# A change to a kernel

A Trainium2 kernel in Tile. Each change is traced through the code before it is run; then its result is given, and at the end why.

## The inputs

From the reference program:

~~~python
D_MODEL = 1024
BATCH = 1
SEQ = 2048
DEPTH = 1
DEC_BATCH = 8
DEC_SEQ = 8
PAST_LEN = 16384
PAGE_SIZE = 128
N_MIXERS = 4
NH = 4
GROUP_WIDTH = D_MODEL // N_MIXERS
HEAD_DIM = GROUP_WIDTH // NH
MIX_WIDTH = N_MIXERS * GROUP_WIDTH
D_FF = 4 * D_MODEL
EPS = 1e-6
RWKV_R_W = 32
RWKV_R_A = 32
RWKV_R_G = 64
RWKV_GN_EPS = 64e-5
GLA_R = 16
GLA_CHUNK = 16
GLA_GATE_NORM = 16.0
DN_CONV = 4
DN_CHUNK = 64
SSM_STATE = 128
SSM_GROUPS = 2
SSM_CONV = 4
SSM_CHUNK = 64
SSM_XBC = GROUP_WIDTH + 2 * SSM_GROUPS * SSM_STATE
RWKV_SIZES = (GROUP_WIDTH, GROUP_WIDTH, GROUP_WIDTH, RWKV_R_W, RWKV_R_A, RWKV_R_G)
GLA_SIZES = (GROUP_WIDTH, GROUP_WIDTH, GROUP_WIDTH, GROUP_WIDTH, GLA_R)
DN_SIZES = (3 * GROUP_WIDTH, GROUP_WIDTH, NH, NH)
SSM_SIZES = (GROUP_WIDTH, SSM_XBC, NH)
RWKV_COLS = sum(RWKV_SIZES)
GLA_COLS = sum(GLA_SIZES)
DN_COLS = sum(DN_SIZES)
SSM_COLS = sum(SSM_SIZES)
IN_SIZES = (RWKV_COLS, GLA_COLS, DN_COLS, SSM_COLS)
P_TOTAL = sum(IN_SIZES)
F32 = jnp.float32
~~~

The reference program's inputs, by name, type and shape:

~~~text
x_prompt: float32 [1, 2048, 1024]
x_sample: float32 [8, 8, 1024]
state_rwkv_shift: float32 [1, 8, 896]
state_rwkv_wkv: float32 [1, 8, 4, 64, 64]
state_gla: float32 [1, 8, 4, 64, 64]
state_dn_conv: float32 [1, 8, 3, 768]
state_dn: float32 [1, 8, 4, 64, 64]
state_ssm_conv: float32 [1, 8, 3, 768]
state_ssm: float32 [1, 8, 4, 64, 128]
c_prompt: float32 [1, 1024]
c_sample: float32 [8, 1024]
ada_w: float32 [1, 1024, 6144]
ada_b: float32 [1, 6144]
norm1_w: float32 [1, 1024]
norm2_w: float32 [1, 1024]
w_in: float32 [1, 1024, 3996]
w_out: float32 [1, 1024, 1024]
w_up: float32 [1, 1024, 4096]
w_down: float32 [1, 4096, 1024]
rwkv_mu: float32 [1, 896]
rwkv_w0: float32 [1, 256]
rwkv_w2: float32 [1, 32, 256]
rwkv_a0: float32 [1, 256]
rwkv_a2: float32 [1, 32, 256]
rwkv_g2: float32 [1, 64, 256]
rwkv_k_k: float32 [1, 256]
rwkv_k_a: float32 [1, 256]
rwkv_r_k: float32 [1, 256]
rwkv_ln_w: float32 [1, 256]
rwkv_ln_b: float32 [1, 256]
gla_gk_w2: float32 [1, 16, 256]
gla_gk_b: float32 [1, 256]
gla_norm_w: float32 [1, 256]
dn_conv_w: float32 [1, 4, 768]
dn_A_log: float32 [1, 4]
dn_dt_bias: float32 [1, 4]
dn_norm_w: float32 [1, 256]
ssm_conv_w: float32 [1, 4, 768]
ssm_conv_b: float32 [1, 768]
ssm_dt_bias: float32 [1, 4]
ssm_A_log: float32 [1, 4]
ssm_D: float32 [1, 4]
ssm_norm_w: float32 [1, 256]
final_norm_w: float32 [1024]
~~~

## The kernel

This version passes the check below. Parts that the changes do not touch are left out, as marked.

~~~python
import math
from contextlib import ExitStack
import numpy as np
import concourse.bass as bass
import concourse.tile as tile
from concourse import mybir
F32 = mybir.dt.float32
F32R = mybir.dt.float32r
U8 = mybir.dt.uint8
AF = mybir.ActivationFunctionType
ALU = mybir.AluOpType
AX = mybir.AxisListType
D = 1024
KT = 8
T_P = 2048
T_S = 64
NT = T_P + T_S
# ... lines 18 to 21 left out
F_BLOCKS = [[(0, 352)], [(352, 360)], [(712, 350), (1062, 350)], [(1412, 350), (1762, 350)]]
AW = 360
AUX_T = 2
WR, WH, WL = 4, 3, 3
A_SLOTS = [[("a0", "a1") if (i > 0) == (q > 0) else ("a2", "a3") for q in range(len(p))] for i, p in enumerate(A_PASSES)]
PCOLS = {"ada_b": 0, "norm1": 48, "norm2": 56, "final": 64}
NPP = 72
class Dense:
    def __init__(self, es, tc, io):
        self.tc, self.nc, self.io = tc, tc.nc, io
        nc = self.nc
        self.const = es.enter_context(tc.tile_pool(name="const", bufs=1))
        self.wp = es.enter_context(tc.tile_pool(name="wpool", bufs=1))
        self.ps = es.enter_context(tc.tile_pool(name="dps", bufs=DPS, space=bass.MemoryType.PSUM))
        self.dram = es.enter_context(tc.tile_pool(name="dram", bufs=1, space=bass.MemoryType.DRAM))
        self.uid = self.lo_i = self.mod_i = 0
        self.held = self.aux = self.w_dma = self.xalloc = None
        self.a_rstd = {}
        nc.scalar.preload_act_table_set("exp_and_others")
        c = self.const
        self.ident = c.tile([128, 128], F32, name="ident")
        nc.sync.dma_start(self.ident, io["c_ident"])
        self.ones = c.tile([128, 128], F32, name="ones")
        nc.vector.memset(self.ones, 1.0)
        self.pp = c.tile([128, NPP], F32, name="pp")
        nc.sync.dma_start(self.pp, io["pp"])
        self.biases = {}
        self.x2 = self.dram.tile([128, KT, NT], F32, name="x2d")
# ... lines 50 to 64 left out
    def psum(self, tag="d"):
        if self.aux is None:
            return self.ps.tile([128, 512], F32, tag="d", name=self.n("psd"))
        pool, bufs = (self.ps, DPS) if tag == "d" else (self.aux, dict(t=AUX_T, e=5 - AUX_T)[tag])
        return pool.tile([128, 512], F32, tag=tag, name=self.n("ps" + tag), bufs=bufs)
    def d2(self, tag="d2", bufs=None):
        return self.sb.tile([128, self.W], F32, tag=tag, name=self.n(tag), bufs=bufs or self.temps)
    def act(self, tags, w, bufs=1):
        return [self.sb.tile([128, KT, w], F32R, tag=tag, name=self.n(tag), bufs=bufs) for tag in tags]
    def wload(self, src):
        nc, out = self.nc, []
        for h in range(2):
            raw = self.wp.tile([128, 512], F32, tag="wr", name=self.n("wr"), bufs=WR)
            hi = self.wp.tile([128, 512], F32R, tag="wh", name=self.n("wh"), bufs=WH)
            lo = self.wp.tile([128, 512], F32R, tag="wl", name=self.n("wl"), bufs=WL)
            self.w_dma = nc.sync.dma_start(raw, src[:, h * 512 : h * 512 + 512]).ins.name
            nc.scalar.copy(hi, raw)
            self.lo_i += 1
            self.lo_eng[self.lo_i % len(self.lo_eng)].tensor_tensor(out=lo, in0=raw, in1=hi.bitcast(F32), op=ALU.subtract)
# ... lines 84 to 88 left out
    def mm3(self, ps, w, ks, first=True, last=True, **kw):
        nc = self.nc
        whi, wlo = w
        for i, (xh, xl) in enumerate(ks):
# ... lines 93 to 103 left out
    def ada(self, raw, halves, psum, tmp):
        nc, c = self.nc, self.const
        self.ada_raw, self.ada_halves, self.ada_psum, self.ada_tiles = raw, halves, psum, []
        cT = tmp[:, 0:256].rearrange("p (k b) -> p k b", b=32)
# ... lines 108 to 110 left out
        sg = tmp[:, 256:328].rearrange("p (k b) -> p k b", b=9)
# ... lines 112 to 115 left out
        self.fold4 = tmp[:, 328:337]
# ... lines 117 to 125 left out
    def ada_part(self, i):
        nc = self.nc
        g, k = (1, 0, 2, 3, 4, 5)[i // 8], i % 8
        raw = self.ada_raw()
        for h in range(2):
            d = nc.sync.dma_start(raw[h], self.io["ada_w"][g, k][:, h * 512 : h * 512 + 512])
            if self.w_dma:
                self.after_w(d)
        self.ada_tiles.append(raw)
# ... lines 135 to 138 left out
        for k, w in enumerate(self.ada_tiles):
# ... lines 140 to 155 left out
    def rstd_bc(self, s, n):
# ... lines 157 to 159 left out
        blocks = [(j, min(bw, n - j * bw)) for j in range(nb)]
        ps = self.psum("t")
        c = self.sb.tile([128, 4], F32, tag="rsc", name=self.n("rsc"), bufs=2)
        for j, m in blocks:
# ... lines 164 to 170 left out
        for j, m in blocks:
            nc.tensor.matmul(ps[:, j * bw : j * bw + m], lhsT=c[:m, j : j + 1].to_broadcast([m, 128]),
                             rhs=self.ident[:m, :m], start=True, stop=True)
        r = self.d2("rstd", 2)
        nc.scalar.copy(r[:, :n], ps[:, :n])
        return r
    def pow(self, ap, ex, p0=0):
        e = self.bias(ex)[p0 : p0 + ap.shape[0]]
        self.nc.gpsimd.tensor_tensor(out=ap, in0=ap, in1=e.to_broadcast(list(ap.shape)), op=ALU.pow)
# ... lines 180 to 185 left out
    def sumsq(self, s, x, first):
# ... lines 187 to 189 left out
        else:
            q = self.d2()[:, : x.shape[1]]
# ... lines 192 to 197 left out
    def modulate(self, src, r, A, shb, t0, n, hi, lo):
        nc = self.nc
        ns = self.split_cols(t0, n)
        for k in range(KT):
            x = self.xload(src, k, t0, n)
            t = self.d2()
# ... lines 204 to 206 left out
            if self.mod_eng() is nc.gpsimd:
# ... lines 208 to 211 left out
                nc.scalar.activation(hi[:, k, ns:n], t[:, ns:n], AF.Identity, bias=sh)
                nc.vector.scalar_tensor_tensor(out=lo[:, k, ns:n], in0=t[:, ns:n], scalar=sh,
                                               in1=hi[:, k, ns:n].bitcast(F32), op0=ALU.add, op1=ALU.subtract)
            if ns:
                xs = x[:, :ns]
                nc.vector.tensor_tensor(out=xs, in0=xs, in1=r[:, :ns], op=ALU.mult)
                nc.vector.tensor_tensor(out=self.b8(xs), in0=self.b8(xs), in1=self.m8(A[:, k, 1:9]), op=ALU.mult)
                nc.vector.tensor_tensor(out=self.b8(xs), in0=self.b8(xs), in1=self.m8(self.mod[:, shb + k, 1:9]), op=ALU.add)
                nc.scalar.copy(hi[:, k, :ns], xs)
                nc.vector.tensor_tensor(out=lo[:, k, :ns], in0=xs, in1=hi[:, k, :ns].bitcast(F32), op=ALU.subtract)
    def hold(self, tile):
        self.held = []
        for k in range(KT):
            self.held.append(tile(k))
            self.xget(self.held[k], self.io["xT"], k, *A_PASSES[0][0])
    def xget(self, t, src, k, t0, n):
        self.nc.sync.dma_start(t[:, :n], src[:, k, t0 : t0 + n])
    def xload(self, src, k, t0, n):
        if t0 == 0 and self.held is not None:
            return self.held[k]
        t = self.d2("xp", self.xs) if self.xalloc is None else self.xalloc()
        self.xget(t, src, k, t0, n)
        return t
    def stage_A(self, i, store, between):
        nc = self.nc
        acts = []
        for q, (t0, n) in enumerate(A_PASSES[i]):
            hi, lo = self.act(A_SLOTS[i][q], n)
            if (t0, n) not in self.a_rstd:
                self.norm_A(t0, n)
            self.modulate(self.io["xT"], self.a_rstd[t0, n], self.A1, 0, t0, n, hi, lo)
            acts.append((t0, n, hi, lo))
            self.held = None
        for j, ct in enumerate([31] + list(range(31))):
            between(j)
            if i + 1 < len(A_PASSES) and j in (16, 22)[: len(A_PASSES[i + 1])]:
                self.norm_A(*A_PASSES[i + 1][j == 22])
            for (t0, n, _, _), ps in zip(acts, self.project(self.io["w_in"][ct], [(n, hi, lo) for _, n, hi, lo in acts])):
                o = self.d2("uo", 2)
                nc.scalar.copy(o[:, :n], ps)
                store(ct, t0, n, o)
    def norm_A(self, t0, n):
        s = self.d2("ssum", 2)
        for k in range(KT):
            self.sumsq(s[:, :n], self.xload(self.io["xT"], k, t0, n)[:, :n], k == 0)
        self.a_rstd[t0, n] = self.rstd_bc(s, n)
    def gated_add(self, dst, ps, base, ct, ns, n):
        nc = self.nc
        nc.vector.scalar_tensor_tensor(out=dst[:, ns:n], in0=ps[:, ns:n], scalar=self.mod[:, base + ct, 0:1], in1=dst[:, ns:n],
                                       op0=ALU.mult, op1=ALU.add)
        if ns:
# ... lines 263 to 273 stand in the diff
                    ps = self.psum("t")
                    for k in range(4):
                        if k % 2 == 0:
                            yc = yload(t0 + j, m, q * 2 + k // 2)
                        nc.tensor.transpose(ps[:, k * m : k * m + m], yc[:m, k % 2 * 128 : k % 2 * 128 + 128], self.ident[:m, :m])
                    p3 = ps[:, : 4 * m].rearrange("p (k m) -> p k m", m=m)
# ... lines 280 to 286 stand in the diff
                self.gated_add(x, ps, 16, ct, self.split_cols(t0, n), n)
                nc.sync.dma_start(self.x2[:, ct, t0 : t0 + n], x[:, :n])
                self.sumsq(s[:, :n], x[:, :n], ct == 0)
            rs.append((s, n))
        return rs
    def F_mod(self, bi, rs, htags, hbufs=1):
        hs = []
        for (t0, n), r in zip(F_BLOCKS[bi], [self.rstd_bc(s[:, :n], n) for s, n in rs]):
            hi, lo = self.act(htags, n, hbufs)
            self.modulate(self.x2, r, self.A2, 24, t0, n, hi, lo)
            hs.append((n, hi, lo))
        return hs
    def split(self, hi, lo, x):
        nc = self.nc
        nc.scalar.copy(hi, x)
        self.lo_i += 1
        self.lo_eng[self.lo_i % len(self.lo_eng)].tensor_tensor(out=lo, in0=x, in1=hi.bitcast(F32), op=ALU.subtract)
    def forms_x(self, bi, rs, slot):
        nc = self.nc
        (ta, n), (tb, _) = F_BLOCKS[bi]
        ra, rb = [self.rstd_bc(s[:, :n], n) for s, n in rs]
        out = [tuple(slot(2 * i + j).bitcast(F32R).rearrange("p (k n) -> p k n", k=4) for j in range(2)) for i in range(7)]
        for k in range(4):
            q = {}
            for name, kk, t0, r in (("11", k, ta, ra), ("12", k, tb, rb), ("22", k + 4, tb, rb), ("21", k + 4, ta, ra)):
                x = self.xload(self.x2, kk, t0, n)
                t = self.d2()[:, :n]
                nc.vector.scalar_tensor_tensor(out=t, in0=x[:, :n], scalar=self.A2[:, kk, 0:1], in1=r[:, :n], op0=ALU.mult, op1=ALU.mult)
                nc.scalar.activation(t, t, AF.Identity, bias=self.mod[:, 24 + kk, 0:1])
                q[name] = t
            sub = lambda a, b, eng: (lambda o: (eng.tensor_tensor(out=o, in0=a, in1=b, op=ALU.subtract), o)[1])(self.d2()[:, :n])
            put = lambda i, x: self.split(out[i][0][:, k], out[i][1][:, k], x)
            put(0, q["11"])
            t1 = sub(q["12"], q["11"], nc.vector)
            t2 = sub(q["22"], t1, nc.vector)
            put(1, t2)
            put(2, q["21"])
            put(3, sub(q["22"], q["12"], nc.gpsimd))
            put(4, t1)
            put(5, sub(q["21"], t2, nc.gpsimd))
            put(6, q["22"])
        return out
    def forms_w(self, srcs, wide):
        nc = self.nc
        raw = []
        for src in srcs:
            for h in range(2):
                t = self.wp.tile([128, 512], F32, tag="wr", name=self.n("wr"), bufs=WR)
                nc.sync.dma_start(t[:, :wide], src[:, h * wide : h * wide + wide])
                raw.append(t[:, :wide])
        a11, a12, a21, a22 = raw
# ... lines 338 to 341 left out
        def parts(x):
            hi = self.wp.tile([128, 512], F32R, tag="wh", name=self.n("wh"), bufs=WH)[:, :wide]
# ... lines 344 to 346 left out
        yield parts(a11)
        s1 = comb(a21, a22, ALU.add)
        s2 = comb(s1, a11, ALU.subtract)
        yield parts(s2)
        yield parts(a12)
        yield parts(comb(a11, a21, ALU.subtract))
        yield parts(s1)
        yield parts(a22)
        yield parts(comb(a12, s2, ALU.subtract))
    def quad(self, srcs, wide, blocks, read):
        ps = {}
        for i, w in enumerate(self.forms_w(srcs, wide)):
            bank, first = (0, 1, 0, 1, 2, 1, 2)[i], i in (0, 1, 4)
            for b, n, xs in blocks:
                if first:
                    ps[b, bank] = self.psum("de"[b])[:, :n]
                p = ps[b, bank]
                hi, lo = xs[i]
                self.mm3(p, w, [(hi[:, k], lo[:, k]) for k in range(wide // 128)], first, True, skip_group_check=True)
                read(b, i, p)
    def up_quad(self, pair, blocks, tmp, out):
        nc = self.nc
        held = {}
        def read(b, i, p):
            n = p.shape[1]
            t = lambda tag: tmp(b, tag)[:, :n]
            if i == 0:
                s = held[b, "s"] = t("s")
                nc.scalar.copy(s, p)
                return
            if i in (1, 3):
                u = held[b, i] = t("u" if i == 1 else "v")
                nc.vector.tensor_tensor(out=u, in0=p, in1=held[b, "s"], op=ALU.add)
                return
            r = t("r")
            if i == 2:
                nc.scalar.activation(r, p, AF.Relu)
            else:
                nc.vector.tensor_tensor(out=r, in0=p, in1=held[b, {4: 3, 5: "s", 6: 1}[i]], op=ALU.add)
                nc.scalar.activation(r, r, AF.Relu)
            nc.scalar.activation(r, r, AF.Square)
            row, col = {2: (0, 0), 4: (1, 1), 5: (1, 0), 6: (0, 1)}[i]
            out(2 * pair + row, 2 * b + col, r)
        self.quad([self.io["w_up"][2 * pair + i] for i in range(2)], 512, blocks, read)
    def F_up(self, bi, hs, ftile, cc):
        nc = self.nc
        tiles = F_BLOCKS[bi]
        b0 = tiles[0][0]
        f = []
        for j in range(4):
            fh, fl = ftile(j)
            for (t0, n), ps in zip(tiles, self.project(self.io["w_up"][cc * 4 + j], hs)):
                o = t0 - b0
                r = self.d2()
                nc.scalar.activation(r[:, :n], ps, AF.Relu)
                nc.scalar.activation(r[:, :n], r[:, :n], AF.Square)
                nc.scalar.copy(fh[:, o : o + n], r[:, :n])
# ... lines 404 to 415 stand in the diff
    def F_down2(self, tiles, f, acc, cc):
        for c2 in range(4):
            w = self.wload(self.io["w_down"][cc, c2])
            for ci in range(2):
                ct = c2 * 2 + ci
                for i, (o, n) in enumerate(tiles):
                    ps = self.psum("de"[i % 2])[:, :n]
                    self.mm3(ps, w[ci], [(fh[:, o : o + n], fl[:, o : o + n]) for fh, fl in f])
                    self.gated_add(acc[ct][:, o : o + n], ps, 40, ct, 0, n)
    def F_end2(self, acc, t0, o, n):
        nc = self.nc
        s = self.d2("ssum", 2)
        for ct in range(KT):
            self.sumsq(s[:, :n], acc[ct][:, o : o + n], ct == 0)
        r = self.rstd_bc(s, n)
        tail = t0 + n == NT
        for ct in range(KT):
            a = acc[ct][:, o : o + n]
            if tail and ct in (2, 5):
                nc.scalar.activation(a, a, AF.Copy, scale=self.P("final", ct))
                nc.gpsimd.tensor_tensor(out=a, in0=a, in1=r[:, :n], op=ALU.mult)
            else:
                nc.vector.scalar_tensor_tensor(out=a, in0=a, scalar=self.P("final", ct), in1=r[:, :n], op0=ALU.mult, op1=ALU.mult)
            nc.sync.dma_start(self.io["yT"][:, ct, t0 : t0 + n], a)
    def F_down(self, bi, f, acc, cc, one=None):
        tiles = F_BLOCKS[bi]
        b0 = tiles[0][0]
        for c2 in range(4):
            w = self.wload(self.io["w_down"][cc, c2])
            for ci in range(2):
                ct = c2 * 2 + ci
                for t0, n in tiles if one is None else [one]:
                    o = t0 - b0
                    ps = self.psum()[:, :n]
                    self.mm3(ps, w[ci], [(fh[:, o : o + n], fl[:, o : o + n]) for fh, fl in f])
                    self.gated_add(acc[:, ct, o : o + n], ps, 40, ct, self.split_cols(t0, n), n)
    def F_acc(self, bi, acc):
        tiles = F_BLOCKS[bi]
        b0, n_all = tiles[0][0], sum(n for _, n in tiles)
        self.nc.sync.dma_start(acc, self.x2[:, :, b0 : b0 + n_all])
    def F_end(self, bi, acc, one=None):
        nc = self.nc
        tiles = F_BLOCKS[bi]
        b0 = tiles[0][0]
        for t0, n in tiles if one is None else [one]:
            o = t0 - b0
            s = self.d2("ssum", 2)
            for ct in range(KT):
                self.sumsq(s[:, :n], acc[:, ct, o : o + n], ct == 0)
            r = self.rstd_bc(s, n)
            tail = t0 + n == NT
            for ct in range(KT):
                a = acc[:, ct, o : o + n]
                if tail and ct in (2, 5):
                    nc.scalar.activation(a, a, AF.Copy, scale=self.P("final", ct))
                    nc.gpsimd.tensor_tensor(out=a, in0=a, in1=r[:, :n], op=ALU.mult)
                else:
                    nc.vector.scalar_tensor_tensor(out=a, in0=a, scalar=self.P("final", ct), in1=r[:, :n], op0=ALU.mult, op1=ALU.mult)
                if ct % 4 == 3 or tail:
                    c = ct if tail else ct - 3
                    nc.sync.dma_start(self.io["yT"][:, c : ct + 1, t0 : t0 + n], acc[:, c : ct + 1, o : o + n])
# ... lines 477 to 487 left out
class Slots:
    def __init__(self, pool):
        self.pool, self.lane = pool, "2"
# ... lines 491 to 495 left out
    def tile(self, shape, dt, tag, name, bufs=1):
        tag = self.tag(tag)
        return self.pool.tile(shape, dt, tag=tag, name=name, bufs=BUFS.get(tag, bufs))
class Mix:
    def __init__(self, K, es, pcols, const):
        self.K, self.tc, self.nc, self.io = K, K.tc, K.nc, K.io
        nc = self.nc
        self.pc = pcols
        self.sb = Slots(es.enter_context(self.tc.tile_pool(name="mix", bufs=1)))
        self.ps = es.enter_context(self.tc.tile_pool(name="mps", bufs=1, space=bass.MemoryType.PSUM))
        self.const = c = const
        self.mp = c.tile([128, pcols["_n"]], F32, name="mp")
        self.nb = c.tile([128, 2, 256], F32, name="nb")
        self.lw = c.tile([128, 256], F32, name="lw")
        self.mk = c.tile([128, 192], F32, name="mk")
        self.x0 = c.tile([128, 256], F32, name="x0")
        self.hm = self.mk[:, 0:2]
        self.m_incl = self.mk[:, 64:128]
        self.m_strict = self.mk[:, 128:192]
# ... lines 515 to 532 left out
    def solve(self, NB, tag, blk=32, merge=True):
# ... lines 534 to 540 left out
        tmp = self.sb.tile([128, 8, 32], F32, tag="Xt", name=self.n("Xt"), bufs=1)
        nc.vector.tensor_copy(X, self.v3(self.x0, 32))
        for j in range(31, 0, -1):
# ... lines 544 to 548 left out
            nc.vector.tensor_tensor(out=tmp[:, :n, :w], in0=X[:, a:hi, j : j + 1].to_broadcast([128, n, w]),
                                    in1=MM[:, j, lo:j].unsqueeze(1).to_broadcast([128, n, w]), op=ALU.mult)
            nc.vector.tensor_tensor(out=X[:, a:hi, lo:j], in0=X[:, a:hi, lo:j], in1=tmp[:, :n, :w], op=ALU.add)
# ... lines 552 to 578 left out
    def init(self):
        nc, c = self.nc, self.const
        for t, src in ((self.mp, self.io["mp"]), (self.mk, self.io["c_masks"]), (self.lw, self.io["lw"]), (self.nb, self.io["nb"][:, 0:2]),
                       (self.x0, self.io["c_x0"])):
# ... lines 583 to 639 left out
    def gates(self, od):
# ... lines 641 to 668 left out
        for tt in range(2):
# ... lines 670 to 673 left out
            pl = self.psum()
            nc.tensor.matmul(pl, lhsT=self.m_seg, rhs=r.rearrange("p k h i -> p (k h i)"), start=True, stop=True)
            Lt = L[:, tt].rearrange("p k x -> p (k x)")
            nc.scalar.activation(Lt, pl, AF.Exp)
# ... lines 678 to 698 left out
    def conv_silu(self, uload, ct, hi, wb, bias, t0, outs):
# ... lines 700 to 708 left out
        for q in range(2):
            w = lambda i: self.cw[:, wb + q * 4 + i : wb + q * 4 + i + 1]
            if bias is None:
# ... lines 712 to 735 left out
    def gdn(self, uload, yout, t0, od=None, gt=None):
# ... lines 737 to 751 left out
        for i, src in enumerate((qT, kT)):
# ... lines 753 to 781 left out
        for p, (qo, ko) in enumerate(((0, 64), (192, 128))):
# ... lines 783 to 787 left out
        for hh in range(2):
            hr = 64 * hh
            ps = self.psum()
            for tt in range(2):
                for pr in range(2):
                    x = (tt * 2 + pr) * 128
                    for j, src in enumerate((kT, qT)):
# ... lines 795 to 802 left out
            qs = slice(hh * 4, hh * 4 + 4)
# ... lines 804 to 845 left out
    def head_norm(self, yN, R, nt, d, sc, eps, eps_ap, wi, z):
# ... lines 847 to 854 left out
        if eps_ap is None:
# ... lines 856 to 861 left out
        if z is not None:
            nc.gpsimd.tensor_tensor(out=yN, in0=yN, in1=z, op=ALU.mult)
    def ssd(self, uload, yout, t0, od=None, gt=None):
# ... lines 865 to 888 left out
        x4 = xD.rearrange("p t (h d) -> p t h d", d=64)
        nc.gpsimd.tensor_tensor(out=x4, in0=x4, in1=D4, op=ALU.mult)
# ... lines 891 to 909 left out
        py = self.psum()
# ... lines 911 to 940 left out
    def gla(self, uload, yout, t0, od=None, gt=None):
# ... lines 942 to 959 left out
        for i, x in enumerate((q, k, v)):
# ... lines 961 to 1020 left out
        for hh in range(2):
            hs = slice(64 * hh, 64 * hh + 64)
# ... lines 1023 to 1051 left out
        for p in range(2):
            pv = self.psum()
            rows = slice(64 * p, 64 * p + 64)
# ... lines 1055 to 1081 left out
    def rwkv_init(self):
# ... lines 1083 to 1089 left out
        nc.vector.tensor_scalar(out=h[:, 2:4], in0=P("a0", 0, 2), scalar1=0.5, scalar2=None, op0=ALU.mult)
# ... lines 1091 to 1139 left out
    def rwkv(self, uload, yout, t0, od=None, gt=None):
# ... lines 1141 to 1212 left out
        W4 = Wx.rearrange("p (a two) b -> p a two b", two=2)
        Wi4, r4, kh4, k24 = self.v3(Wi, 128), q4(r), q4(kh), q4(k2)
        for par, dst in enumerate(first(AR)):
# ... lines 1216 to 1218 left out
        for par, dst in enumerate(first(KB)):
# ... lines 1220 to 1232 left out
        for p in range(2):
            o, b = 64 * p, 64 * (1 - p)
            ca = 64 * (1 - p)
            for hh in range(2):
# ... lines 1237 to 1244 left out
                qs = slice(hh * 4, hh * 4 + 4)
# ... lines 1246 to 1260 left out
        self.gn_fold(128, 2, [(slice(0, 64), VP[0:64, :, 0]), (slice(64, 128), VP[64:128, :, 1])], bonus, gN, gc)
# ... lines 1262 to 1308 left out
    def group_norm(self, yN, R, nt, gN, c, src=None, sq=None):
# ... lines 1310 to 1313 left out
        y0 = y4 if src is None else self.v3(src, 64)
        sq = (self.t() if sq is None else sq)[0:R, : nt * 256].rearrange("p (a b) -> p a b", b=64)
# ... lines 1316 to 1339 left out
    def s_inter(self, st, act, slots):
# ... lines 1341 to 1343 left out
        for pr in range(2):
            for b in range(8):
                for hh in range(2):
                    hs = slice(64 * hh, 64 * hh + 64)
# ... lines 1348 to 1360 left out
    def rwkv_s(self, uload):
# ... lines 1362 to 1438 left out
        for hh in range(2):
            hs = slice(64 * hh, 64 * hh + 64)
# ... lines 1441 to 1444 left out
            qs = slice(hh * 2, hh * 2 + 2)
# ... lines 1446 to 1475 left out
        for pr in range(2):
            py = self.psum()
            for hh in range(2):
                hd = pr * 2 + hh
                vx = self.s_expand(VP[:, hd * 64 : hd * 64 + 64], slice(0, 128))
# ... lines 1481 to 1486 left out
        self.gn_fold(64, 1, [(slice(0, 64), VP[0:64].unsqueeze(1))], ns[0:64, 0:4], gN[0:64, 0:1], gc)
        self.group_norm(yN, 64, 1, gN[0:64, 0:1], gc)
        self.s_yout(yN, 0)
    def gates_s(self, od):
# ... lines 1491 to 1513 left out
        pl = self.psum()
        nc.tensor.matmul(pl, lhsT=self.m8_seg, rhs=r.rearrange("p k i -> p (k i)"), start=True, stop=True)
        Lf = L.rearrange("p k x -> p (k x)")
        nc.scalar.activation(Lf, pl, AF.Exp)
# ... lines 1518 to 1538 left out
    def conv_silu_s(self, uload, ct, hi, wb, bias, init):
# ... lines 1540 to 1543 left out
        for q in range(2):
# ... lines 1545 to 1548 left out
            if bias is None:
# ... lines 1550 to 1568 left out
    def gdn_s(self, uload, gt):
# ... lines 1570 to 1613 left out
        for hh in range(2):
            hs = slice(64 * hh, 64 * hh + 64)
            ps = self.psum()
            for pr in range(2):
                for j, src in enumerate((kT[hs, pr, 0:64], qT[hs, pr])):
# ... lines 1619 to 1622 left out
            qs = slice(hh * 2, hh * 2 + 2)
# ... lines 1624 to 1649 left out
        self.s_update(S0, lambda hd: kN[64:128, hd * 64 : hd * 64 + 64], lambda hd: w[64:128, hd * 64 : hd * 64 + 64], slice(64, 128),
# ... lines 1651 to 1666 left out
    def ssd_s(self, uload, gt):
# ... lines 1668 to 1676 left out
        R = slice(0, 64)
# ... lines 1678 to 1696 left out
        for i, tag in enumerate(("KQ", "MM")):
# ... lines 1698 to 1707 left out
        py = self.psum()
# ... lines 1709 to 1718 left out
        for i, Z0 in enumerate(Zh):
            zv = Z0.rearrange("p b h d -> p (b h) d")
            nc.gpsimd.tensor_tensor(out=zv, in0=zv, in1=el[:, 16 * i : 16 * i + 16].unsqueeze(2).to_broadcast([128, 16, 64]), op=ALU.mult)
        for hd in range(4):
# ... lines 1723 to 1725 left out
            for i, Z0 in enumerate(Zh):
                nc.vector.tensor_tensor(out=Z0[:, :, hd], in0=Z0[:, :, hd], in1=self.v3(ps[:, 256 * i : 256 * i + 256], 64), op=ALU.add)
        for i, Z0 in enumerate(Zh):
# ... lines 1729 to 1733 left out
    def gla_s(self, uload, od):
# ... lines 1735 to 1751 left out
        for i, x in enumerate((q, k, v)):
            for j in range(2):
                uload(x[:, j].rearrange("p (b x) -> p b x", x=8), TG + 2 * i + j)
        R = slice(0, 64)
# ... lines 1756 to 1763 left out
        nc.scalar.activation(E, b8, AF.Exp, scale=i16, bias=l8)
        nc.vector.tensor_tensor(out=q1, in0=q, in1=E, op=ALU.mult)
        E = v2()
        nc.scalar.activation(E, b8, AF.Exp, scale=-i16)
        nc.vector.tensor_tensor(out=k1, in0=k, in1=E, op=ALU.mult)
        E = v2()
        g8 = lambda ap: fl(ap).rearrange("p (a b) -> p a b", b=8)
        last = g8(b8)[:, :, 7:8]
        nc.vector.tensor_tensor(out=g8(E), in0=last.to_broadcast([128, 16, 8]), in1=g8(b8), op=ALU.subtract)
        nc.scalar.activation(E, E, AF.Exp, scale=i16)
        nc.vector.tensor_tensor(out=k7, in0=k, in1=E, op=ALU.mult)
        el = self.t()[:, :16]
        nc.scalar.activation(el.unsqueeze(2), last, AF.Exp, scale=i16)
        A = self.t()[R, :256].rearrange("p (a b) -> p a b", b=64)
        nc.gpsimd.memset(A, 0.0)
        for hh in range(2):
            hs = slice(64 * hh, 64 * hh + 64)
            ps = self.psum()
            for pr in range(2):
                nc.tensor.matmul(ps[R, pr * 64 : pr * 64 + 64], lhsT=k1[hs, pr], rhs=q1[hs, pr], start=True, stop=True)
            nc.vector.copy_predicated(A[:, hh * 2 : hh * 2 + 2], self.m8i.unsqueeze(1).to_broadcast([64, 2, 64]), self.v3(ps[R, 0:128], 64))
        ps = self.psum()
        for pr in range(2):
            nc.tensor.transpose(ps[R, pr * 128 : pr * 128 + 128], k7[:, pr], self.K.ident)
        kN = self.p2("Na")[R, 0]
        nc.scalar.copy(kN, ps[R, 0:256])
        S0 = self.s_state("gla0", "AR")
        ti = self.s_inter(S0, q1.unsqueeze(2), 1)
        po = self.psum()
        for pr in range(2):
            nc.tensor.matmul(po[R, pr * 128 : pr * 128 + 128], lhsT=ti[:, pr, 0], rhs=self.K.ident, start=(pr == 0), stop=False, skip_group_check=True)
        for hd in range(4):
            nc.tensor.matmul(po[R, hd * 64 : hd * 64 + 64], lhsT=A[:, (hd % 2) * 2 + hd // 2], rhs=vN[:, hd * 64 : hd * 64 + 64],
                             start=False, stop=(hd == 3), skip_group_check=True)
        yN = self.p2("yN")[:, 0:1]
        nc.scalar.copy(yN[R, 0], po[R, 0:256])
        e4 = el.rearrange("p (r b) -> p r b", r=2)
        self.s_update(S0, lambda hd: kN[:, hd * 64 : hd * 64 + 64], lambda hd: vN[:, hd * 64 : hd * 64 + 64], R,
                      lambda pr: e4[:, pr].unsqueeze(2), "s_gla")
        z = self.gate_s(uload, TG + 6)
        self.head_norm(yN, 64, 1, 64, 1.0, EPS, None, 2, z)
        self.s_yout(yN, 1)
MC = [("mu", 7), ("w0", 2), ("a0", 2), ("k_k", 2), ("k_a", 2), ("r_k", 2), ("gk_b", 2), ("dn_cw", 24), ("ssm_cw", 24), ("ssm_cb", 6)]
def mcols():
    o, d = 0, {}
    for n, w in MC:
        d[n] = o
        o += w
    d["_n"] = o
    return d
SAMPLE = 0
# ... lines 1815 to 1821 stand in the diff
class Lanes:
    def __init__(self, tc):
        self.tc, self.cur = tc, None
        self.at = {"1": 0, "2": 0, "dense": 1000000}
    def level(self):
        self.at["1"] = self.at["2"] = max(self.at["1"], self.at["2"])
    def use(self, lane):
        if self.cur:
            self.at[self.cur] = self.tc.cur_priority
        self.cur = lane
        self.tc.cur_priority = self.at[lane]
def build(tc, io):
    nc = tc.nc
    with ExitStack() as es:
        lo = [nc.gpsimd, nc.vector]
        lanes = Lanes(tc)
        lanes.use("dense")
        K = Dense(es, tc, io)
        tiles = [tn for p in A_PASSES for tn in p]
        u_d = [[K.dram.tile([128, n], F32, name=f"u{ct}_{i}") for i, (_, n) in enumerate(tiles)] for ct in range(32)]
        y_d = [K.dram.tile([S if b < 8 else T_S, D], F32, name=f"yd{b}") for b in range(9)]
        def store(ct, t0, n, o):
            i = [t for t, _ in tiles].index(t0)
            nc.sync.dma_start(u_d[ct][i], o[:, :n])
            if i == 0:
                nc.sync.dma_start(io["u_s"][ct], o[:, 0:T_S])
            if i == len(tiles) - 1:
                nc.sync.dma_start(io["u_p"][ct], o[:, n - 3 : n])
        def pieces(t0, n):
            for i, (a, w) in enumerate(tiles):
                lo, hi = max(t0, a), min(t0 + n, a + w)
                if lo < hi:
                    yield i, lo - a, lo - t0, hi - lo
        def uload(dst, ct, t0, n, rows=128):
            for i, a, o, w in pieces(T_S + t0, n):
                nc.sync.dma_start(dst[:, o : o + w], u_d[ct][i][0:rows, a : a + w])
        def uload_s(dst, ct):
            (i, a, _, w), = pieces(0, T_S)
            nc.sync.dma_start(dst, u_d[ct][i][:, a : a + w].rearrange("p (b x) -> p b x", x=8))
        def yout(m, t0, yN):
            nc.sync.dma_start(y_d[t0 // S][:, m * 256 : m * 256 + 256].rearrange("(t p) c -> p t c", p=128), yN)
        def yload(t0, m, q):
            t = (K.d2("xp", K.xs) if K.xalloc is None else K.xalloc())[:, :256]
            for b, a0, a1 in [(8, 0, T_S)] + [(b, T_S + b * S, T_S + b * S + S) for b in range(8)]:
                lo, hi = max(t0, a0), min(t0 + m, a1)
                if lo < hi:
                    nc.sync.dma_start(t[lo - t0 : hi - t0], y_d[b][lo - a0 : hi - a0, q * 256 : q * 256 + 256])
            return t
        p1 = tc.tile_pool(name="phase1", bufs=1, side="right")
        pm = ExitStack()
        p1s = p1.__enter__()
        K.phase(p1s, AW, 3, 3, lo)
        M = Mix(K, pm, mcols(), p1s)
        tags = [("r", t) for t in ("AR", "KB", "KBn", "VP", "G2")] + [("d", t) for t in ("L", "KQ", "MM")]
        turn, more = [0], []
# ... lines 1877 to 1879 left out
        def ada_raw():
            i = turn[0]
            turn[0] += 1
            if 8 <= i < 14:
                if not more:
                    a = p1s.tile([128, 2, 1024], F32, tag="a3 a0 a1".split()[(i - 8) // 2], name=K.n("ada"), bufs=1)
                    more.extend([a[:, 1], a[:, 0]])
                raw = more.pop()
            else:
                who, tag = tags[i % len(tags)]
                M.sb.who(who)
                raw = M.p4(tag, "ada")
            return [raw[:, 0:512], raw[:, 512:1024]]
# ... lines 1893 to 1905 left out
            nc.sync.dma_start(od[:, :T_S], u_d[TO][j][0:48, a : a + w])
            lanes.level()
            lanes.use("2")
            gt = M.gates_s(od)
            for f, lane, x in ((M.rwkv_s, "1", ()), (M.gdn_s, "2", (gt,)), (M.ssd_s, "2", (gt,)), (M.gla_s, "1", (od,))):
                lanes.use(lane)
                f(uload_s, *x)
        M.yout_s = lambda m, yN: nc.sync.dma_start(y_d[8][:, m * 256 : m * 256 + 256], yN[0:T_S, 0])
        done, first = 0, {}
        for i in range(len(A_PASSES)):
            def between(j):
                if i == 0:
                    K.ada_part(16 + j)
                if i == len(A_PASSES) - 1 and j == OUT_AT:
                    first["rs"] = K.F_out(0, yload, ("a0", "a1"))
                if i == len(A_PASSES) - 1 and j == MOD_AT:
                    first["hs"] = K.F_mod(0, first["rs"], ("a0", "a1"))
            K.stage_A(i, store, between)
            if i == 0:
                K.ada_fold(K.A2, "norm2", 32)
                M.init()
                M.sample_init()
            end = sum(n for p in A_PASSES[: i + 1] for _, n in p) - T_S
            while done < 8 and (done + 1) * S <= end:
                t0 = done * S
                lanes.level()
                lanes.use("2")
                od = M.odd(uload, t0, S)
                gt = M.gates(od)
                for f, lane in ((M.rwkv, "1"), (M.gdn, "2"), (M.ssd, "2"), (M.gla, "1")):
                    lanes.use(lane)
                    f(uload, yout, t0, od, gt)
                if done == SAMPLE:
                    sample()
                done += 1
            lanes.use("dense")
        lanes.level()
        lanes.use("1")
        for name, t in (("p_wkv", M.r_Y), ("p_gla", M.g_S[M.g_i]), ("p_dn", M.d_S), ("p_ssm", M.s_Z)):
            nc.sync.dma_start(io[name], t)
        pm.close()
        lanes.use("dense")
        pl = es.enter_context(tc.tile_pool(name="left", bufs=1, side="left", reuse_waits="tile"))
        hs = first["hs"]
        for bi in range(SMALL):
            final = bi == SMALL - 1
            n = F_BLOCKS[bi][0][1]
            acc = p1s.tile([128, KT, n], F32, tag="a2", name=K.n("acc"), bufs=1)
            f0 = p1s.tile([128, 2, 4, n], F32R, tag="a3", name=K.n("f"), bufs=1)
            K.F_acc(bi, acc)
            for cc in range(8):
# ... lines 1957 to 1967 stand in the diff
        W2 = 4 * BIG
        slots = {}
# ... lines 1970 to 1981 stand in the diff
        K.phase(pl, BIG, D2_BUFS, None, lo)
        K.xalloc = lambda: pr.tile([128, BIG], F32, tag="r2", name=K.n("r2"), bufs=4)
        x3 = K.forms_x(two[1], rs2, lambda i: slot(pr, f"z{i}"))
        f_d = [K.dram.tile([128, W2], F32, name=f"fd{i}") for i in range(32)]
        T0 = F_BLOCKS[two[0]][0][0]
# ... lines 1987 to 2025 stand in the diff
def _layout(inp):
    cat = np.concatenate
    v = lambda a: a.reshape(-1, 128).T
    o = {}
    x = cat([inp["x_sample"].reshape(T_S, D), inp["x_prompt"][0]], 0)
    o["xT"] = x.T.reshape(KT, 128, NT).transpose(1, 0, 2)
    c = cat([inp["c_prompt"], inp["c_sample"]], 0)
    o["cT"] = c.T.reshape(KT, 128, 9).transpose(1, 0, 2)
    o["ada_w"] = inp["ada_w"][0].reshape(KT, 128, 6, D).transpose(2, 0, 1, 3)
    w = inp["w_in"][0]
    z = lambda n: np.zeros((D, n), w.dtype)
    g, d, s = 896, 896 + 1040, 896 + 1040 + 1032
    odd = cat([w[:, g + 1024 : g + 1040], z(16), w[:, d + 1024 : d + 1028], w[:, s + 1024 : s + 1028], w[:, d + 1028 : d + 1032], z(84)], 1)
    o["w_in"] = _tiles(cat([w[:, :896], w[:, d : d + 1024], w[:, s + 256 : s + 1024], w[:, s : s + 256], w[:, g : g + 1024], odd], 1))
    o["w_out"] = _tiles(inp["w_out"][0])
    o["w_up"] = _tiles(inp["w_up"][0])
    o["w_down"] = inp["w_down"][0].reshape(8, 4, 128, 4, 2, 128).transpose(0, 3, 2, 4, 1, 5).reshape(8, 4, 128, 1024)
    o["pp"] = cat([v(inp["ada_b"][0]), v(inp["norm1_w"][0]), v(inp["norm2_w"][0]), v(inp["final_norm_w"])], 1)
    conv = lambda a: a.reshape(4, 6, 128).transpose(2, 1, 0).reshape(128, 24)
    o["mp"] = cat([v(inp[n][0]) for n in ("rwkv_mu", "rwkv_w0", "rwkv_a0", "rwkv_k_k", "rwkv_k_a", "rwkv_r_k", "gla_gk_b")]
                  + [conv(inp["dn_conv_w"][0]), conv(inp["ssm_conv_w"][0]), v(inp["ssm_conv_b"][0])], 1)
    nb = np.stack([inp[n][0] for n in ("rwkv_ln_w", "rwkv_ln_b", "dn_norm_w", "ssm_norm_w", "gla_norm_w")])
    o["nb"] = np.broadcast_to(nb[None], (128, 5, 256))
    o["lw"] = cat([inp["rwkv_w2"][0], inp["rwkv_a2"][0], inp["rwkv_g2"][0]], 0)
    n4 = cat([inp[n][0] for n in ("dn_dt_bias", "ssm_dt_bias", "dn_A_log", "ssm_A_log", "ssm_D")])
    o["n4"] = np.broadcast_to(n4[None], (128, 20))
    o["gw"] = inp["gla_gk_w2"][0]
    st = lambda a: a.reshape(8, 2, 2, 64, 64).transpose(2, 3, 1, 0, 4).reshape(128, 2, 8, 64)
    o["wkv0"] = st(inp["state_rwkv_wkv"][0].swapaxes(-1, -2))
    o["gla0"] = st(inp["state_gla"][0])
    o["dn0"] = st(inp["state_dn"][0])
    o["ssm0"] = inp["state_ssm"][0].transpose(3, 0, 1, 2)
    o["shift0"] = inp["state_rwkv_shift"][0].reshape(8, 7, 128).transpose(2, 1, 0)
    cv = lambda a: a.reshape(8, 3, 6, 128).transpose(3, 2, 0, 1)
    o["dnconv0"] = cv(inp["state_dn_conv"][0])
    o["ssmconv0"] = cv(inp["state_ssm_conv"][0])
    return o
def _constants():
    o = {"c_ident": np.eye(128, dtype=np.float32)}
    p, i = np.arange(128)[:, None], np.arange(128)[None]
    j, k = p % 64, np.arange(64)[None]
    m = np.zeros((128, 192), np.float32)
    m[:, 0:1], m[:, 1:2] = p < 64, p >= 64
    m[:, 64:128], m[:, 128:192] = j <= k, j < k
    o["c_masks"] = m
    x0 = np.zeros((128, 8, 32), np.float32)
    for a in range(128):
        for q in range(8):
            x0[a, q, 4 * q + a % 4] = 1
    o["c_x0"] = x0.reshape(128, 256)
    same = p // 64 == i // 64
# ... lines 2077 to 2082 left out
def _results(r):
# ... lines 2084 to 2097 left out
    return tuple(np.ascontiguousarray(a) for a in out)
def kernel(**inputs):
# ... lines 2100 to 2103 left out
    io = {n: nc.dram_tensor(n, a.shape, mybir.dt.from_np(a.dtype), kind="ExternalInput").ap() for n, a in arrays.items()}
    for n, shape in _OUTS.items():
        io[n] = nc.dram_tensor(n, shape, F32, kind="ExternalOutput").ap()
# ... lines 2107 to 2110 left out
~~~

## The check

Each version is built for the chip and then run in the instruction-level simulator with its race detector on. The run must end, and the outputs must be finite and agree with the reference within bounds. A version can fail by a data race, a semaphore race, a deadlock, NaN or inf, wrong values, a read of memory that it has not written, or a refusal by the build. The simulator fills memory that was never written with NaN and refuses most reads of bytes that still belong to an earlier tile. Tile gives a tile its slot at its first write; tiles of one tag take their slots in the order in which the code first writes them, while other ready work may be reordered; a deadlock over slots is found when the kernel is built.

## Change 1, to the kernel above

~~~diff
--- before.py
+++ after.py
@@ -263,11 +263,11 @@
             q = self.d2()[:, :ns]
             nc.vector.tensor_tensor(out=self.b8(q), in0=self.b8(ps[:, :ns]), in1=self.m8(self.mod[:, base + ct, 1:9]), op=ALU.mult)
             nc.vector.tensor_tensor(out=dst[:, :ns], in0=dst[:, :ns], in1=q, op=ALU.add)
-    def F_out(self, bi, yload, ytags, act=None):
+    def F_out(self, bi, yload, ytags, which=slice(None), stag="ssum"):
         nc = self.nc
         rs = []
-        for i, (t0, n) in enumerate(F_BLOCKS[bi]):
-            hi, lo = self.act(ytags, n) if act is None else act(ytags[i], n)
+        for t0, n in F_BLOCKS[bi][which]:
+            hi, lo = self.act(ytags, n)
             for j in range(0, n, 128):
                 m = min(128, n - j)
                 for q in range(2):
@@ -280,7 +280,7 @@
                     h = hi[:, q * 4 : q * 4 + 4, j : j + m]
                     nc.scalar.copy(h, p3)
                     nc.vector.tensor_tensor(out=lo[:, q * 4 : q * 4 + 4, j : j + m], in0=p3, in1=h.bitcast(F32), op=ALU.subtract)
-            s = self.d2("ssum", 2)
+            s = self.d2(stag, 2)
             for ct in range(KT):
                 ps, = self.project(self.io["w_out"][ct], [(n, hi, lo)], "e")
                 x = self.xload(self.io["xT"], ct, t0, n)
@@ -404,12 +404,12 @@
                 nc.vector.tensor_tensor(out=fl[:, o : o + n], in0=r[:, :n], in1=fh[:, o : o + n].bitcast(F32), op=ALU.subtract)
             f.append((fh, fl))
         return f
-    def hidden(self, f_d, cc, slot):
+    def hidden(self, f_d, cc, take, raws, parts):
         f = []
         for j in range(4):
-            raw = slot()
+            raw = take(raws)
             self.nc.sync.dma_start(raw.bitcast(F32), f_d[cc * 4 + j])
-            hi, lo = slot(), slot()
+            hi, lo = take(parts), take(parts)
             self.split(hi, lo, raw.bitcast(F32))
             f.append((hi, lo))
         return f
@@ -1815,7 +1815,7 @@
 OUT_AT = 10
 MOD_AT = 26
 D2_BUFS = 10
-SOLO = 2
+SOLO = 4
 SMALL = sum(len(b) == 1 for b in F_BLOCKS)
 NB = max(map(len, F_BLOCKS))
 BIG = max(n for b in F_BLOCKS[SMALL:] for _, n in b)
@@ -1957,11 +1957,14 @@
                 f = K.F_up(bi, hs, lambda j: (f0[:, 0, j], f0[:, 1, j]), cc)
                 if cc == 7:
                     rs = K.F_out(bi + 1, yload, ("a0", "a1"))
+                    if final:
+                        rs2 = K.F_out(bi + 2, yload, ("a0", "a1"), slice(0, 1), "uo")
                 K.F_down(bi, f, acc, cc)
             if not final:
                 hs = K.F_mod(bi + 1, rs, ("a0", "a1"))
                 K.F_end(bi, acc)
         K.aux = es.enter_context(tc.tile_pool(name="aux", bufs=1, space=bass.MemoryType.PSUM))
+        rs2 += K.F_out(SMALL + 1, yload, ("a0", "a1"), slice(1, 2), "uo")
         K.phase(pl, BIG, D2_BUFS, None, lo)
         K.xalloc = K.d2
         two = (SMALL, SMALL + 1)
@@ -1970,12 +1973,9 @@
         def slot(pool, tag):
             slots[tag] = pool.tile([128, W2], F32R, tag=tag, name=K.n("sl"), bufs=1)
             return slots[tag]
-        def y_act(tags, n):
-            t = [slot(pl, tag).rearrange("p (k n) -> p k n", k=4) for tag in tags]
-            return [HalfTiles(t[:2]), HalfTiles(t[2:])]
-        rs2 = K.F_out(two[1], yload, [["x0", "x1", "x2", "x3"], ["x4", "x5", "x6", "x7"]], y_act)
         x2 = K.forms_x(two[0], rs, lambda i: slot(pl, f"x{i}"))
         K.phase(p1s, AW, 3, 3, lo)
+        K.xalloc = None
         K.F_end(SMALL - 1, acc)
         p1.__exit__(None, None, None)
         pr = es.enter_context(tc.tile_pool(name="right", bufs=1, side="right", reuse_waits="tile"))
@@ -1987,39 +1987,36 @@
         tmp = lambda b, tag: K.xalloc() if tag == "r" and b else K.d2()
         fout = lambda ct, q, r: nc.sync.dma_start(f_d[ct][:, q * BIG : q * BIG + BIG], r)
         blocks = [(0, BIG, x2), (1, BIG, x3)]
-        for p in range(16):
-            K.up_quad(p, blocks[:1] if p < SOLO else blocks, tmp, fout)
-        for p in range(SOLO):
+        late = list(range(16 - SOLO, 16))
+        for p in late:
+            K.up_quad(p, blocks[:1], tmp, fout)
+        for p in range(16 - SOLO):
+            K.up_quad(p, blocks, tmp, fout)
+        for p in late:
             K.up_quad(p, blocks[1:], tmp, fout)
-        free = [f"x{i}" for i in range(12)] + [f"z{i}" for i in range(6, 14)]
+        raws = [f"x{i}" for i in range(4)]
+        free = [f"x{i}" for i in range(4, 12)] + [f"z{i}" for i in range(6, 14)]
         acc = []
         for ct, tag in enumerate(["x12", "x13"] + [f"z{i}" for i in range(6)]):
             t = slot(pl if tag[0] == "x" else pr, tag).bitcast(F32)
             nc.sync.dma_start(t, K.x2[:, ct, T0:])
             acc.append(t)
-        turn = [0]
-        def take():
-            tag = free[turn[0] % len(free)]
-            turn[0] += 1
+        turn = {id(raws): 0, id(free): 0}
+        def take(tags):
+            tag = tags[turn[id(tags)] % len(tags)]
+            turn[id(tags)] += 1
             return slot(pl if tag[0] == "x" else pr, tag)
         tiles4 = [(i * BIG, BIG) for i in range(4)]
-        f = K.hidden(f_d, 0, take)
+        f = K.hidden(f_d, 0, take, raws, free)
         for cc in range(8):
             cur = f
             if cc < 7:
-                f = K.hidden(f_d, cc + 1, take)
+                f = K.hidden(f_d, cc + 1, take, raws, free)
                 K.F_down2(tiles4, cur, acc, cc)
-        for i, (o, n) in enumerate(tiles4):
-            K.F_down2([(o, n)], cur, acc, 7)
-            K.F_end2(acc, T0 + o, o, n)
-class HalfTiles:
-    def __init__(self, halves):
-        self.halves = halves
-    def __getitem__(self, key):
-        p, k = key[0], key[1]
-        if isinstance(k, int):
-            return self.halves[k // 4][(p, k % 4) + tuple(key[2:])]
-        return self.halves[k.start // 4][(p, slice(k.start % 4, k.start % 4 + k.stop - k.start)) + tuple(key[2:])]
+        for part in (tiles4[:2], tiles4[2:3], tiles4[3:]):
+            K.F_down2(part, cur, acc, 7)
+            for o, n in part:
+                K.F_end2(acc, T0 + o, o, n)
 def _tiles(w):
     k, c = w.shape
     return w.reshape(k // 128, 128, c // 128, 128).transpose(2, 1, 0, 3).reshape(c // 128, 128, k)
~~~

### Trace

**1. The diff, hunk by hunk.**
- `F_out`: drops `act`, adds `which` and `stag`. Activations always come from `self.act(ytags, n)`, and the sum tile is `self.d2(stag, 2)`.
- `hidden`: `slot()` becomes `take(raws)` for the loaded tile and `take(parts)` for hi and lo.
- `SOLO` goes from 2 to 4.
- Last small block, cc == 7: adds `F_out(bi + 2, ..., slice(0, 1), "uo")`. After `K.aux` opens, the second half of that block runs with `slice(1, 2), "uo"`, before `K.phase(pl, ...)`.
- `y_act` and the old `rs2` line go. `K.xalloc = None` is added before `F_end`.
- The up loops are reordered. `raws` is x0..x3 and `free` has 16 tags. The final down projection runs in three parts, and `HalfTiles` goes.

**2. Shapes and slices.** `F_BLOCKS` has two single blocks, then two pairs, so SMALL = 2, BIG = 350 and `two` = (2, 3). At bi = 1, `bi + 2` is 3, and `slice(0, 1)` gives (1412, 350). `SMALL + 1` is also 3, and `slice(1, 2)` gives (1762, 350). Both halves are covered once, and the one-element lists concatenate to the two entries that `ra, rb` unpacks. No printed caller still passes `act`, and `y_act`, the only printed maker of `HalfTiles`, is gone too.

**3. Tags a0 and a1 (bufs=1).** Does the new use collide with `hs` of block 1? The cc = 7 `F_up` precedes `F_out(2)`, and it is the last reader of `hs`; `F_down` reads f0 under a3. Four activation pairs of width 350 then follow in turn, each consumed by its own `project` calls before the next is written. A width of 350 is below the 360 already held under those tags. This closes.

**4. Sum tiles while p1s is open.** `rs` holds both "ssum" slots until `forms_x(two[0], rs, ...)`. If the new sums used "ssum", a third request would wait on a reader still to come. They use "uo", whose two slots were last used by `stage_A`, whose stores were issued before this phase. rs2[0] and rs2[1] fill exactly two slots, with no third request. `F_end` takes an "ssum" slot after `forms_x` has read `rs`. No cycle over slots arises here.

**5. PSUM and xalloc in the moved half.** `K.aux` is open, so "t" comes from aux with 2 buffers and "e" with 3, as for the old `rs2` call. `K.sb` is still p1s with W = 360, and `xalloc` is still None, so `yload` and `xload` use "xp". The p1s tags are all old ones. `F_end` calls no `xload`, so `K.xalloc = None` does not alter it.

**6. Lifetime of rs2.** Where are its tiles read? The order is: both `F_out` halves with `K.sb` = p1s; `K.phase(pl, ...)`; `forms_x(two[0], rs, ...)`; `K.phase(p1s, ...)`; `F_end`; `p1.__exit__(None, None, None)`; `pr` opened with `side="right"`; `K.phase(pl, ...)`; then `x3 = K.forms_x(two[1], rs2, ...)`. Its first act is `self.rstd_bc(s[:, :n], n) for s, n in rs`, which reads both "uo" tiles. They belong to p1s, which has been closed. In the old code the sum was allocated after `K.phase(pl, ...)`, so it lived in pl, which stays open.

The bytes are on the right side, which `pr` now owns for z0..z13 and r2: 14 × 1400 × 4 = 78,400 bytes plus 4 × 1400 = 5,600 bytes per partition.

**7. Can anything still protect those two tiles?** Tile releases are made per tile and depend on all its accessors. If accesses after the exit still count, a `pr` tile overlaying "uo" would wait for the `rstd_bc` matmuls. In code order those reads precede the first r2 DMA and the first z write, and they need nothing from `pr`, so they could finish first. That would save the version. Nothing printed extends the tiles past the exit, though: no copy into pl is made, and no line delays the close. The printed code therefore reads a tile outside its pool's lifetime, while r2 loads of `self.x2` need no `rstd_bc` result and are otherwise free to run early.

**8. Up loops.** `late` = 12..15. First trip: p = 12 with b = 0 only. Middle: p = 0..11 with both. Last: p = 15 with b = 1. Every p meets both blocks, and `out(2 * pair + row, 2 * b + col, r)` covers all 32 f_d rows and four columns. x2 is last read at p = 11 and x3 at p = 15. Tile orders the f_d loads after their stores.

**9. Slot rotation.** `hidden(0)` uses raws x0..x3 and parts x4..x11. `hidden(1)` uses the raws again and parts z6..z13. `hidden(2)` returns to x4..x11, after the code has emitted `F_down2` for cc = 0, their last reader. `hidden(7)` takes z6..z13 after cc = 5 was consumed. The accumulators use x12, x13 and z0..z5, disjoint from both lists. The two `id()` keys differ because both lists are alive. This is clean.

**10. Final parts.** The parts are [(0,350),(350,350)], [(700,350)] and [(1050,350)]. Each runs `F_down2` before `F_end2` on its own columns, so the accumulators are complete when scaled. PSUM tags are d, e for the pair and d for the singles. All 1400 columns are written once.

**11. Weighing.** Rotation, coverage, PSUM tags and the three-part ending hold. The one real fault is step 6: rs2's sums live in p1s and are first read by `forms_x` after `p1.__exit__`, when the region is `pr`'s. Accessor-based releases could still order it, so passing remains quite possible. The likelier forecast is a refused read of bytes no longer held by that tile; a refusal at build is the next possibility.

Verdict before the run: it reads memory that it has not written, or goes out of bounds (chance of passing: 42 in 100).

### Result

The version passed the check. It also gave the right result on a Trainium2 chip.

## Why change 1 passed

A near version deadlocked:

~~~text
DeadlockException: Deadlock detected!
Tile ssum_4888_26746 (needed by I-26788, InstActivation from kernel.py::189) is waiting for a slot of tag 'ssum' of pool 'phase1' (bufs=2); all of that tag's slots are held by ssum_4704_25896, ssum_4796_26323.
Tile xp_4949_27046 (needed by I-27047, InstDMACopy from kernel.py::228) is waiting for a slot of tag 'xp' of pool 'phase1' (bufs=3); all of that tag's slots are held by xp_4896_26784, xp_4931_26958, xp_4940_27002.
Tile d2_4932_26962 (needed by I-26963, InstActivation from kernel.py::192) is waiting for a slot of tag 'd2' of pool 'phase1' (bufs=3); all of that tag's slots are held by d2_4905_26830, d2_4914_26874, d2_4923_26918.
[cut]
~~~

From that version to this one:

~~~diff
--- before.py
+++ after.py
@@ -264,5 +264,5 @@
             nc.vector.tensor_tensor(out=self.b8(q), in0=self.b8(ps[:, :ns]), in1=self.m8(self.mod[:, base + ct, 1:9]), op=ALU.mult)
             nc.vector.tensor_tensor(out=dst[:, :ns], in0=dst[:, :ns], in1=q, op=ALU.add)
-    def F_out(self, bi, yload, ytags, which=slice(None)):
+    def F_out(self, bi, yload, ytags, which=slice(None), stag="ssum"):
         nc = self.nc
         rs = []
@@ -281,5 +281,5 @@
                     nc.scalar.copy(h, p3)
                     nc.vector.tensor_tensor(out=lo[:, q * 4 : q * 4 + 4, j : j + m], in0=p3, in1=h.bitcast(F32), op=ALU.subtract)
-            s = self.d2("ssum", 2)
+            s = self.d2(stag, 2)
             for ct in range(KT):
                 ps, = self.project(self.io["w_out"][ct], [(n, hi, lo)], "e")
@@ -1959,5 +1959,5 @@
                     rs = K.F_out(bi + 1, yload, ("a0", "a1"))
                     if final:
-                        rs2 = K.F_out(bi + 2, yload, ("a0", "a1"), slice(0, 1))
+                        rs2 = K.F_out(bi + 2, yload, ("a0", "a1"), slice(0, 1), "uo")
                 K.F_down(bi, f, acc, cc)
             if not final:
@@ -1965,5 +1965,5 @@
                 K.F_end(bi, acc)
         K.aux = es.enter_context(tc.tile_pool(name="aux", bufs=1, space=bass.MemoryType.PSUM))
-        rs2 += K.F_out(SMALL + 1, yload, ("a0", "a1"), slice(1, 2))
+        rs2 += K.F_out(SMALL + 1, yload, ("a0", "a1"), slice(1, 2), "uo")
         K.phase(pl, BIG, D2_BUFS, None, lo)
         K.xalloc = K.d2
~~~

The easiest place to break is the sum tile of `F_out`. For block 2, `rs` holds two "ssum" tiles of phase1, and that tag has two slots. Both stay held until `forms_x(two[0], rs, ...)` reads them. The new `F_out` calls for block 3 come earlier in the code, and `forms_x` takes its "t" tiles behind those of the second call, which in turn waits behind the first, so here a third "ssum" could never get a slot.

`s = self.d2(stag, 2)` with "uo" keeps this right. The last tiles of that tag came from `stage_A` and can be released, and the two new sums fill its two slots.

The near version took "ssum" there. Its message says `ssum_4888_26746` waits while `ssum_4704_25896` and `ssum_4796_26323` hold both slots; most likely these are rs2's first sum and the two of `rs`. The "xp" and "d2" waits are likely knock-on. The rule, that a tile of a full tag waits for a release, is shown by the message.

The other risk is reading the "uo" tiles after `p1.__exit__`. Tile's releases depend on all of a tile's accessors, and `pr` is opened with `reuse_waits="tile"`. The `rstd_bc` reads precede `pr`'s first writes in the code and need no `pr` tile, so waiting for them makes no cycle. The pass fits that ordering; the pool's own mechanism is not printed. The result was right on the chip too.

The trace in hindsight. Step 6 lists the order of the lines correctly, but its "which `pr` now owns" led step 7 to the false conclusion "The printed code therefore reads a tile outside its pool's lifetime". Step 11 repeats this as "The one real fault is step 6", and the verdict rests on it. It was assumed that the Python `__exit__` ends the life of the tiles at once. Step 7 itself set out the opposite rule, that a release depends on all accessors, and then dropped it because no copy into pl was printed; none was needed.

The passing text opens `pr` with `reuse_waits="tile"`, an argument that steps 6 and 7 never quote, although it points to waiting per tile. Step 7's claim that r2 loads are "otherwise free to run early" leaves out, for an r2 tile on the bytes of "uo", the rule that a release depends on all accessors, and so does its "Nothing printed extends the tiles past the exit". The kernel before the change had its rs2 sums in pl, so it did not put this to use for them.

Step 4 was right and named the exact fault of the near version. The byte counts of step 6 and the rotations of step 9 recount correctly.

To carry over. When work is moved ahead of the reader of tiles that fill a tag, count the slots still held and give the new long-lived tiles a tag with free slots. For a read after a Tile pool's exit, look at what the reusing pool waits for before calling the bytes lost.
